# Two-layer transformer trunk with attention, convolution, pooling and routed expert feed-forward

A Trainium2 kernel in raw Bass, and a series of changes to it. Each change is traced through the code, then its result is given.

The kernel runs two mixing layers (attention, gated convolution and windowed pooling), a dense feed-forward after layer 0, and a routed mixture of experts for the last layer. Weights stream by DMA through a ring of five slots, extended to seven for the experts, while the tensor engine works on eight PSUM banks and the scalar and vector engines evacuate the results and, with the Pool engine, transform them. In the trunk, each unit of PSUM work is announced on `psum_ready` and its evacuation on `taken`. In the expert loop, units rotate over banks 0 to 3 with `e_full` and `e_taken`, while the down projection accumulates in banks 4 to 7, announced on `y_ready` and evacuated by the scalar engine with `yT_ready`. Each expert has EU = 13 + ET units, and the waits on `e_full` and `e_taken` are absolute counts of the form e * EU plus an offset.

## The inputs

The reference program's inputs, by name, type and shape:

~~~text
x: float32 [1, 256, 1024]
meta: float32 [16, 1024]
norm_mix: float32 [2, 1024]
w_in: float32 [2, 1024, 5384]
b_in: float32 [2, 5384]
q_norm: float32 [2, 64]
k_norm: float32 [2, 64]
w_attn_o: float32 [2, 512, 1024]
conv_w: float32 [2, 31, 256]
conv_b: float32 [2, 256]
conv_ln_g: float32 [2, 256]
conv_ln_b: float32 [2, 256]
w_conv_o: float32 [2, 256, 1024]
pool_w: float32 [2, 4, 64, 64]
pool_scale: float32 [2, 256]
w_pool_o: float32 [2, 256, 1024]
w_out: float32 [2, 1024, 1024]
norm_ffn: float32 [2, 1024]
w_ff_gate: float32 [1, 1024, 2816]
w_ff_up: float32 [1, 1024, 2816]
w_ff_down: float32 [1, 2816, 1024]
w_router: float32 [1, 1024, 8]
b_router: float32 [1, 8]
w_e_gate: float32 [1, 8, 1024, 3584]
w_e_up: float32 [1, 8, 1024, 3584]
w_e_down: float32 [1, 8, 3584, 1024]
~~~

## The kernel

This version passes the check below. Parts that the changes do not touch are left out, as marked.

~~~python
from contextlib import ExitStack
import numpy as np
import concourse.bass as bass
from concourse import mybir
ALU = mybir.AluOpType
ACT = mybir.ActivationFunctionType
F32 = mybir.dt.float32
I32 = mybir.dt.int32
U32 = mybir.dt.uint32
AX_X = mybir.AxisListType.X
P = 128
BANK = 512
BANKS = 8
def trunk_program(nc, x, meta, norm_mix, w_in, b_in, q_norm, k_norm, w_attn_o, conv_w, conv_b, conv_ln_g,
                  conv_ln_b, w_conv_o, pool_w, pool_scale, w_pool_o, w_out, norm_ffn, w_ff_gate, w_ff_up,
                  w_ff_down, w_router, b_router, w_e_gate, w_e_up, w_e_down, out):
    _, SEQ, D = x.shape
    META = meta.shape[0]
    DEPTH, _, IN_W = w_in.shape
    HD = q_norm.shape[1]
    ATT_W = w_attn_o.shape[1]
    HEADS = ATT_W // HD
    TAPS, CONV_W = conv_w.shape[1:]
    GROUPS, GW = pool_w.shape[1:3]
    POOL_W = GROUPS * GW
    D_FF = w_ff_gate.shape[2]
    EXPERTS, D_FE = w_e_gate.shape[1], w_e_gate.shape[3]
    L = META + SEQ
    assert DEPTH == 2 and SEQ == 2 * P and META == 16 and 2 * HD == P and 2 * GW == P
    KD = D // P
    QT = ATT_W // P
    CT = CONV_W // P
    PT_ = POOL_W // P
    GT = 3 * KD
    FT = D_FF // P
    ET = D_FE // P
    COL_F = 3 * ATT_W
    COL_CONV = COL_F + HEADS
    COL_POOL = COL_CONV + 2 * CONV_W
    COL_GATE = COL_POOL + POOL_W
    PAD_C = TAPS - 1
    PAD_P = 16
    EPS_RMS, EPS_LN = 1e-6, 1e-5
    NEG = -1e30
    TOK = [(0, META), (META, P), (META + P, P)]
    S_COL = {2: (0, L), 1: (L, META + P), 0: (L + META + P, META)}
    SW = L + META + P + META
    WIDTHS = (72, 104, 144, 256)
    SLOTS = SEQ
    assert WIDTHS[-1] == SLOTS
    BW = 4096
    blocks = []
    for l in range(DEPTH):
        def cols(w, c0, n):
            return w[:, c0:c0 + n].rearrange("(k p) n -> p k n", p=P), w.shape[0] // P, n
# ... lines 56 to 75 left out
    RING = 5
    ERING = 7
    index = {b[0]: n for n, b in enumerate(blocks)}
    NB = len(blocks)
    FB = ET // 4
    EB = 3 * FB
    assert EB % ERING == 0
    ESEQ = [("g", 0), ("u", 0)]
# ... lines 84 to 117 left out
    NU = len(order)
    U_PG, U_H, U_Y, U_O = 4, 5, 5 + ET, 9 + ET
    EU = U_O + 4
    ctx = ExitStack()
    with ctx:
        def sb(name, shape, dt=F32):
            return ctx.enter_context(nc.sbuf_tensor(name, shape, dt))
        def sem(name):
            return ctx.enter_context(nc.semaphore(name))
        psum = [ctx.enter_context(nc.psum_tensor(f"bank{i}", [P, BANK], F32)) for i in range(BANKS)]
# ... lines 128 to 151 left out
        WP = PT_ * (PAD_P + L)
# ... lines 153 to 170 left out
        NA = 2 * KD + 3 * QT + 2 * CT + PT_ + GT + 3 * CT + PT_ + 2
        NT = TAPS * CT
# ... lines 173 to 191 left out
        def flat(t):
            return t[:, :, :].rearrange("p a t -> p (a t)")
# ... lines 194 to 272 left out
        N_PAR = [15 + 4, 15 + 4 + 2]
        def tokens_of(l):
            return 0 if l == 0 else META
        def eslot(b, k):
            i = b % ERING
            flat_slot = ring[:, i, :] if i < RING else spare[:, (i - RING) * BW:(i - RING + 1) * BW]
            return flat_slot.rearrange("p (k n) -> p k n", k=k)
        def block_ap(name):
            _, _, k, n = blocks[index[name]]
            return ring[:, index[name] % RING, 0:k * n].rearrange("p (k n) -> p k n", k=k)
        C_MIX, C_FFN = 0, KD
        C_Q = 2 * KD
        C_K = C_Q + QT
        C_V = C_K + QT
        C_CONV = C_V + QT
        C_POOL = C_CONV + 2 * CT
        C_GATE = C_POOL + PT_
        C_CB = C_GATE + GT
        C_LG = C_CB + CT
        C_LB = C_LG + CT
        C_PS = C_LB + CT
        C_QN = C_PS + PT_
        C_KN = C_QN + 1
        assert C_KN + 1 == NA <= P and NT <= P
        def pcol(l, c):
            return par[:, 2 * l, c:c + 1]
        def tap(l, t, c):
            return par[:, 2 * l + 1, CT * t + c:CT * t + c + 1]
# ... lines 301 to 317 left out
        KB = (FT + 7) // 8
        for half in range(2):
            last_unit["ff_down", half, KB - 1] = ("ffd", 4 * half + 3)
            for k in range(KB - 1):
                down_used_at["ff_down", half, k] = half * (KB - 1) + k + 1
        def wait_used(eng, n):
            name = blocks[n][0]
            if name in down_used_at:
                eng.wait_ge(down_used, down_used_at[name])
            else:
                eng.wait_ge(psum_ready, unit[last_unit[name]] + 1)
        last_in_slot = {s: max(n for n in range(NB) if n % RING == s) for s in range(RING)}
        used_before = {s: sum(n % RING == s for n in range(NB)) for s in range(RING)}
        used_before.update({s: 0 for s in range(RING, ERING)})
        def free_unit(eng, name):
            n = unit[name]
            if n >= BANKS:
                eng.wait_ge(taken, n - BANKS + 1)
            return psum[n % BANKS]
        def ready_unit(eng, name):
            eng.wait_ge(psum_ready, unit[name] + 1)
            return psum[unit[name] % BANKS]
        def wait_taken(eng, name):
            eng.wait_ge(taken, unit[name] + 1)
        def wait_etaken(eng, e, u):
            eng.wait_ge(e_taken, e * EU + (u + 2))
        def residual(n, kt):
            return (("x", kt), ("out", 0, kt), ("ffd", kt), ("out", 1, kt))[n]
        def score_tiles(l):
            return (2, 1, 0) if l == 0 else (2, 1)
        def scored(l, h, n):
            return sum(len(score_tiles(i)) * HEADS for i in range(l)) + len(score_tiles(l)) * h + n
        class Steps:
            def __init__(self, eng, semaphore):
                self.eng, self.semaphore, self.n = eng, semaphore, 0
            def did(self, instruction):
                self.n += 1
                instruction.then_inc(self.semaphore, 1)
                return self.n
            def settle(self, n=None):
                self.eng.wait_ge(self.semaphore, self.n if n is None else n)
        block = ctx.enter_context(nc.Block())
        @block.sync
        def _(sp):
            sp.dma_start(xload, x[0].rearrange("(j p) n -> p j n", p=P)).then_inc(s_x, 16)
            sp.dma_start(mload, meta).then_inc(s_x, 16)
            for n, (name, src, k, cols_) in enumerate(blocks):
                if n >= RING:
                    wait_used(sp, n - RING)
                dst = ring[:, n % RING, 0:k * cols_].rearrange("p (k n) -> p k n", k=k)
                sp.dma_start(dst, src).then_inc(slot_full[n % RING], 16)
            def expert_block(e, b):
                kind, i = ESEQ[b]
                if kind == "d":
                    src = w_e_down[0][bass.ds(e, 1), i * BANK:(i + 1) * BANK, :].rearrange("a (k p) n -> p (a k) n", p=P)
                else:
                    w = w_e_gate if kind == "g" else w_e_up
                    src = w[0][bass.ds(e, 1), :, i * BANK:(i + 1) * BANK].rearrange("a (k p) n -> p (a k) n", p=P)
                sp.dma_start(eslot(b, 4 if kind == "d" else KD), src).then_inc(slot_full[b % ERING], 16)
            def wait_expert_block(e, b):
                kind, i = ESEQ[b]
                if kind == "d" and i == FB - 1:
                    sp.wait_ge(y_ready, e * 4 + 4)
                elif kind == "d":
                    sp.wait_ge(e_down_used, e * (FB - 1) + (i + 1))
                else:
                    sp.wait_ge(e_full, e * EU + (U_H + 4 * i + 4))
            for b in range(ERING):
                if b < RING:
                    wait_used(sp, last_in_slot[b])
                else:
                    sp.wait_ge(m_ready, DEPTH * KD)
                expert_block(0, b)
            with sp.Fori(0, EXPERTS - 1) as e:
                for b in range(ERING, EB):
                    wait_expert_block(e, b - ERING)
                    expert_block(e, b)
                for b in range(ERING):
                    wait_expert_block(e, b + EB - ERING)
                    expert_block(e + 1, b)
            for b in range(ERING, EB):
                wait_expert_block(EXPERTS - 1, b - ERING)
                expert_block(EXPERTS - 1, b)
            for n, (j, half) in enumerate((j, half) for j in range(2) for half in range(2)):
                wait_etaken(sp, EXPERTS - 1, U_O + n)
                sp.dma_start(out[0, j * P:(j + 1) * P, half * BANK:(half + 1) * BANK],
                             hacc[:, j, half * BANK:(half + 1) * BANK]).then_inc(s_out, 16)
            sp.wait_ge(s_out, 4 * 16)
        @block.gpsimd
        def _(pool):
            steps = Steps(pool, pool_step)
            for l in range(DEPTH):
                steps.did(pool.memset(pw[:, l], 0.0))
            steps.settle()
            for l in range(DEPTH):
                r = rows[:, 2 * l, :]
                for at, src in ((C_MIX, norm_mix[l]), (C_FFN, norm_ffn[l]), (C_Q, b_in[l, 0:COL_F]),
# ... lines 415 to 427 left out
            pool.dma_start(wr[:, :, :], w_router[0].rearrange("(k p) n -> p k n", p=P)).then_inc(s_par[1], 16)
            pool.dma_start(br_bc[:, :], b_router.broadcast_to([P, EXPERTS])).then_inc(s_par[1], 16)
            pool.memset(ident[:, :], 0.0).then_inc(consts, 1)
            pool.memset(ones[:, :], 1.0).then_inc(consts, 1)
# ... lines 432 to 443 left out
            for l in range(DEPTH):
# ... lines 445 to 448 left out
                wait_taken(pool, ("pool", l, PT_ - 1))
                def shifted(dst, src, n, tiles):
                    steps.settle()
                    steps.did(pool.tensor_tensor(dst[:, tiles, PAD_P:], src[:, tiles, PAD_P:],
                                                 src[:, tiles, PAD_P - n:PAD_P + L - n], ALU.add))
                shifted(psa, ppad, 1, slice(0, 2))
                shifted(psb, psa, 2, slice(0, 2))
                shifted(psa, psb, 4, slice(1, 2))
                shifted(psb, psa, 8, slice(1, 2))
                for g in range(GROUPS):
                    b, c, w = GW * (g % 2), g // 2, 2 ** (g + 1)
                    total = (psa, psb)[g % 2]
                    steps.settle()
                    steps.did(pool.tensor_scalar(poolo[b:b + GW, c, PAD_P:], total[b:b + GW, c, 2 * PAD_P:], 1.0 / w, None, ALU.mult))
                    if l == 0 and g == 0:
                        pool.wait_ge(rcnt_ready, 1)
                    steps.did(pool.tensor_tensor(poolo[b:b + GW, c, 0:PAD_P], total[b:b + GW, c, PAD_P:2 * PAD_P],
                                                 rcnt[b:b + GW, c, :], ALU.mult))
                steps.settle()
                for c in range(PT_):
                    pool.tensor_tensor(poolo[:, c, :], poolo[:, c, :], ppad[:, c, PAD_P:], ALU.subtract).then_inc(pool_mix, 1)
                wait_taken(pool, ("fbc", l, HEADS - 1))
                steps.did(pool.tensor_copy(fbm[:, :, S_COL[1][0]:S_COL[1][0] + S_COL[1][1]], fbm[:, :, 0:S_COL[1][1]]))
                steps.settle()
                steps.did(pool.tensor_copy(fbm[0:META, :, S_COL[0][0]:S_COL[0][0] + META], fbm[0:META, :, 0:META]))
                steps.settle()
                for j, n in ((0, META), (1, P), (2, P)):
                    c0 = S_COL[j][0] + S_COL[j][1] - n
                    v = fbm[0:n, :, c0:c0 + n]
                    if j > 0:
                        pool.wait_ge(fbm_ready, 3 * l + j)
                    pool.affine_select(out=v, in_=v, compare_op=ALU.is_ge, fill=-NEG, base=0,
                                       pattern=[[0, HEADS], [-1, n]], channel_multiplier=1).then_inc(fbm_ready, 1)
                t0 = tokens_of(l)
                for d in range(KD):
                    wait_taken(pool, ("yp", l, d))
                    steps.did(pool.tensor_tensor(mT[:, d, t0:], gates[:, 0, d, t0:], gates[:, 1, d, t0:], ALU.add))
                    steps.settle()
                    pool.tensor_tensor(mT[:, d, t0:], mT[:, d, t0:], gates[:, 2, d, t0:], ALU.add).then_inc(m_ready, 1)
            pool.wait_ge(psum_ready, unit["pv", DEPTH - 1, HEADS - 1] + 1)
            pool.dma_start(gbc, norm_ffn[DEPTH - 1:DEPTH, :].broadcast_to([P, D])).then_inc(s_gbc, 16)
        @block.tensor
        def _(pe):
            def need(name):
                n = index[name]
                pe.wait_ge(slot_full[n % RING], 16 * (n // RING + 1))
            def project(name, w, c0, rhs, kts, t0=0, out_rows=P):
                bank = free_unit(pe, name)
                for kt in range(kts):
                    mm = nc.tensor.matmul(bank[0:out_rows, t0:L], w[:, kt, c0:c0 + P], rhs(kt), start=(kt == 0), stop=(kt == kts - 1))
                mm.then_inc(psum_ready, 1)
            def norm_sum(name, k):
                bank = free_unit(pe, name)
                for kt in range(KD):
                    pe.wait_ge(sq_ready, k * KD + kt + 1)
                    mm = nc.tensor.matmul(bank[:, 0:L], ones[:, :], sq[:, kt, :], start=(kt == 0), stop=(kt == KD - 1))
                mm.then_inc(psum_ready, 1)
# ... lines 506 to 520 left out
            for l in range(DEPTH):
                t0 = tokens_of(l)
                norm_sum(("norm", l), 2 * l)
                def normed(kt, c0=0):
                    return hn[:, kt, c0:]
                def wait_normed(kt):
                    pe.wait_ge(hn_ready, 2 * l * KD + kt + 1)
                    return hn[:, kt, :]
# ... lines 529 to 594 left out
                def gate_tile(g):
                    if g % 4 == 0:
                        need(("gate", l, g // 4))
                    project(("gate", l, g), block_ap(("gate", l, g // 4)), g % 4 * P, lambda kt: hn[:, kt, t0:], KD, t0)
                def scores(h):
                    b, i = HD * (h % 2), h // 2
                    bank = free_unit(pe, ("s", l, h))
                    if h == 0:
                        pe.wait_ge(qk_ready, (l + 1) * 2 * QT)
                    for j in score_tiles(l):
                        a, n = TOK[j]
                        c0, keys = S_COL[j]
                        mm = nc.tensor.matmul(bank[0:n, c0:c0 + keys], qkT[b:b + HD, i, a:a + n], qkT[b:b + HD, QT + i, 0:keys],
                                              start=True, stop=True)
                    mm.then_inc(psum_ready, 1)
# ... lines 610 to 622 left out
                def values(h):
                    b, c = HD * (h % 2), slice(h * HD, (h + 1) * HD)
                    bank = free_unit(pe, ("pv", l, h))
                    wait_taken(pe, ("ptm", l, h))
                    nc.tensor.matmul(bank[b:b + HD, t0:L], vtok[0:META, 0, c], ptm[:, t0:L], start=True, stop=False)
                    nc.tensor.matmul(bank[b:b + HD, META:L], vtok[:, 1, c], pt[:, 0:2 * P], start=False, stop=False)
                    nc.tensor.matmul(bank[b:b + HD, META + P:L], vtok[:, 2, c], pt[:, 2 * P:3 * P], start=False,
                                     stop=True).then_inc(psum_ready, 1)
# ... lines 631 to 651 left out
                def mixed(kt):
                    pe.wait_ge(m_ready, l * KD + kt + 1)
                    return mT[:, kt, t0:]
# ... lines 655 to 659 left out
                if l == 0:
                    norm_sum(("norm", "ffn"), 1)
                    def ffn_normed(kt):
                        pe.wait_ge(hn_ready, KD + kt + 1)
                        return hn[:, kt, :]
# ... lines 665 to 669 left out
                    for half in range(2):
                        banks = []
                        for k in range(KB):
# ... lines 673 to 675 left out
                            for d in range(4):
                                if k == 0:
                                    banks.append(free_unit(pe, ("ffd", 4 * half + d)))
                                for kt in range(ks):
                                    f = 8 * k + kt
                                    if half == 0 and d == 0:
                                        wait_taken(pe, ("ffu", f))
                                    mm = nc.tensor.matmul(banks[d][:, 0:L], w[:, kt, d * P:(d + 1) * P], hidden[:, f, :],
# ... lines 684 to 688 left out
            for n in range(4):
                j, half = n // 2, n % 2
                a = TOK[j + 1][0]
                bank = free_unit(pe, ("htok", n))
                for d in range(4):
                    if j == 0:
                        wait_taken(pe, residual(3, 4 * half + d))
                    tr = nc.tensor.transpose(bank[:, d * P:(d + 1) * P], hT[:, 4 * half + d, a:a + P], ident[:, :])
                tr.then_inc(psum_ready, 1)
            bank = free_unit(pe, ("logit",))
            pe.wait_ge(wrg_ready, 1)
            for j in range(2):
                a = TOK[j + 1][0]
                for kt in range(KD):
                    mm = nc.tensor.matmul(bank[:, j * EXPERTS:(j + 1) * EXPERTS], hT[:, kt, a:a + P], wrg[:, kt, :],
                                          start=(kt == 0), stop=(kt == KD - 1))
            mm.then_inc(psum_ready, 1)
            bank = free_unit(pe, ("pos",))
            pe.wait_ge(mask_ready, 2)
            for c, terms in enumerate((((strict, 0),), ((ones[:, :], 0), (strict, 1)), ((ones[:, :], 0), (ones[:, :], 1)))):
                for n, (lhs, j) in enumerate(terms):
                    mm = nc.tensor.matmul(bank[:, c * EXPERTS:(c + 1) * EXPERTS], lhs, mask[:, j, 0:EXPERTS],
                                          start=(n == 0), stop=(n == len(terms) - 1))
            mm.then_inc(psum_ready, 1)
            pe.wait_ge(routed, 2)
            pe.wait_ge(xs_ready, 1)
            pe.wait_ge(taken, NU)
            def expert(e, width):
                def unit_bank(u):
                    if u < 4:
                        if u == 0:
                            wait_etaken(pe, e, -1)
                    else:
                        wait_etaken(pe, e, u - 4)
                    return psum[u % 4]
                def landed(b):
                    pe.wait_ge(slot_full[b % ERING], e * (16 * (EB // ERING)) + 16 * (used_before[b % ERING] + b // ERING + 1))
                pe.wait_ge(sel_ready, e * 4 + 4)
                for u in range(4):
                    bank = unit_bank(u)
                    for d in range(2):
                        kt = 2 * u + d
                        for j in range(2):
                            mm = nc.tensor.matmul(bank[:, d * SLOTS:d * SLOTS + width], xs[:, j, kt * P:(kt + 1) * P],
                                                  psel[:, j, 0:width], start=(j == 0), stop=(j == 1))
                    mm.then_inc(e_full, 1)
                bank = unit_bank(U_PG)
                tiles = [(s, min(P, width - s * P)) for s in range(-(-width // P))]
                for s, n in tiles:
                    for j in range(2):
                        tr = nc.tensor.transpose(bank[0:n, s * SEQ + j * P:s * SEQ + (j + 1) * P], pgat[:, j, s * P:s * P + n], ident[:, :])
                tr.then_inc(e_full, 1)
                def down(i):
                    b = epos["d", i]
                    landed(b)
                    w = eslot(b, 4)
                    for d in range(KD):
                        for f in range(4):
                            if d == 0:
                                wait_etaken(pe, e, U_H + 4 * i + f)
                            mm = nc.tensor.matmul(psum[4 + d // 2][:, d % 2 * SLOTS:d % 2 * SLOTS + width],
                                                  w[:, f, d * P:(d + 1) * P], act[:, i % 2, f, 0:width],
                                                  start=(i == 0 and f == 0 and d % 2 == 0), stop=(i == FB - 1 and f == 3),
                                                  skip_group_check=True)
                        if i == FB - 1 and d % 2 == 1 and d < KD - 1:
                            mm.then_inc(y_ready, 1)
                    mm.then_inc(y_ready if i == FB - 1 else e_down_used, 1)
                for i in range(FB):
                    bg, bu = epos["g", i], epos["u", i]
                    landed(bg)
                    landed(bu)
                    for f in range(4):
                        bank = unit_bank(U_H + 4 * i + f)
                        for col, b in ((0, bg), (SLOTS, bu)):
                            w = eslot(b, KD)
                            for kt in range(KD):
                                if i == 0 and f == 0 and col == 0:
                                    wait_etaken(pe, e, kt // 2)
                                mm = nc.tensor.matmul(bank[:, col:col + width], w[:, kt, f * P:(f + 1) * P], xg[:, kt, 0:width],
                                                      start=(kt == 0), stop=(kt == KD - 1))
                        mm.then_inc(e_full, 1)
                    if i > 0:
                        down(i - 1)
                down(FB - 1)
                units = [(s, half) for s, n in tiles for half in range(2)]
                for u, (s, half) in enumerate(units):
                    n = tiles[s][1]
                    bank = unit_bank(U_Y + u)
                    for d in range(4):
                        if s == 0:
                            pe.wait_ge(yT_ready, e * 4 + (2 * half + d // 2 + 1))
                        tr = nc.tensor.transpose(bank[0:n, d * P:(d + 1) * P], yT[:, 4 * half + d, s * P:s * P + n], ident[:, :])
                    tr.then_inc(e_full, 1 if u < len(units) - 1 else 5 - len(units))
                for u in range(4):
                    j, half = u // 2, u % 2
                    bank = unit_bank(U_O + u)
                    if u < 2:
                        wait_etaken(pe, e, U_Y + 2 * (len(tiles) - 1) + half)
                    for s, n in tiles:
                        mm = nc.tensor.matmul(bank[:, 0:BANK], pgT[0:n, s, j * P:(j + 1) * P], ytok[0:n, s, half * BANK:(half + 1) * BANK],
                                              start=(s == 0), stop=(s == len(tiles) - 1))
                    mm.then_inc(e_full, 1)
            def by_width(e, tokens, widths):
                if len(widths) == 1:
                    expert(e, widths[0])
                    return
                with pe.If(tokens <= widths[0]):
                    expert(e, widths[0])
                with pe.Else():
                    by_width(e, tokens, widths[1:])
                    pe.nop()
            with pe.Fori(0, EXPERTS) as e:
                tokens = pe.value_load(count[0:1, bass.ds(e, 1)], min_val=0, max_val=SLOTS)
                by_width(e, tokens, WIDTHS)
        @block.scalar
        def _(act_e):
            a_ = nc.scalar.activation
            steps = Steps(act_e, act_step)
            def root(n):
                wait_taken(act_e, (("norm", 0), ("norm", "ffn"), ("norm", 1))[n])
                a_(rms[:, 0, :], rms[:, 0, :], ACT.Sqrt).then_inc(root_ready, 1)
            def squares(n):
                for kt in range(KD):
                    wait_taken(act_e, residual(n, kt))
                    a_(sq[:, kt, :], hT[:, kt, :], ACT.Square).then_inc(sq_ready, 1)
            for l in range(DEPTH):
# ... lines 815 to 817 left out
                for c in range(CT):
                    wait_taken(act_e, ("conv", l, CT + c))
                    a_(conv_in[:, CT + c, :], conv_in[:, CT + c, :], ACT.Sigmoid).then_inc(glu_gate, 1)
                for i in range(2 * QT):
                    wait_taken(act_e, ("qk"[i // QT], l, i % QT))
                    a_(fbm[:, i, 0:L], qkT[:, i, :], ACT.Square).then_inc(qk_sq, 1)
                wait_taken(act_e, ("mean", l))
                for c in range(CT):
                    a_(csq[:, c, :], cy[:, c, :], ACT.Square).then_inc(centred_sq, 1)
                wait_taken(act_e, ("var", l))
                a_(rms[:, 1, :], rms[:, 1, :], ACT.Sqrt).then_inc(ln_root, 1)
                for c in range(CT):
                    act_e.wait_ge(ln_scaled, l * CT + c + 1)
                    a_(csq[:, c, :], cy[:, c, :], ACT.Silu, bias=pcol(l, C_LB + c)).then_inc(conv_act, 1)
                for i in range(2 * QT):
                    wait_taken(act_e, ("qk_ms", l, i))
                    a_(silu[:, i % 2, :], rms[:, i % 2, :], ACT.Sqrt).then_inc(qk_root, 1)
                wait_taken(act_e, ("fg", l))
                steps.did(a_(fga[:, :], fg[:, :], ACT.Abs))
                steps.settle()
                steps.did(a_(fge[:, :], fga[:, :], ACT.Exp, scale=-1.0))
                steps.settle()
                a_(fgl[:, :], fge[:, :], ACT.Ln, bias=ones[:, 0:1]).then_inc(fg_log, 1)
                for h in range(HEADS):
                    s = sc[:, h % 2, :]
                    for n, j in enumerate(score_tiles(l)):
                        m, (c0, keys) = TOK[j][1], S_COL[j]
                        act_e.wait_ge(max_ready, scored(l, h, n) + 1)
                        a_(s[0:m, c0:c0 + keys], s[0:m, c0:c0 + keys], ACT.Exp, bias=nmax[0:m, h % 2, j:j + 1],
                           accum_out=rsum[0:m, h % 2, j:j + 1]).then_inc(exp_ready, 1)
                    act_e.wait_ge(rinv_ready, l * HEADS + h + 1)
                    for j in score_tiles(l):
                        m, (c0, keys) = TOK[j][1], S_COL[j]
                        a_(s[0:m, c0:c0 + keys], s[0:m, c0:c0 + keys], ACT.Copy,
                           scale=rinv[0:m, h % 2, j:j + 1]).then_inc(probs_ready, 1)
                wait_taken(act_e, ("gate", l, GT - 1))
                for d in range(KD):
                    a_(gates[:, :, d, t0:], gates[:, :, d, t0:], ACT.Sigmoid).then_inc(gate_ready, 1)
                if l == 0:
                    squares(1)
                    root(1)
                    for f in range(FT):
                        bank = ready_unit(act_e, ("ffg", f))
                        if f >= 2:
                            wait_taken(act_e, ("ffu", f - 2))
                        a_(silu[:, f % 2, :], bank[:, 0:L], ACT.Silu).then_inc(silu_ready, 1)
            for j in range(2):
                wait_taken(act_e, ("htok", 2 * j + 1))
                if j > 0:
                    act_e.wait_ge(ss_ready, j)
                a_(tok_sq, hacc[:, j, :], ACT.Square, accum_out=ss[:, j:j + 1]).then_inc(ss_ready, 1)
            act_e.wait_ge(sms_ready, 1)
            a_(srt[:, :], sms[:, :], ACT.Sqrt).then_inc(srt_ready, 1)
            act_e.wait_ge(gap_ready, 1)
            a_(pexp[:, :], gap[:, :], ACT.Exp).then_inc(pexp_ready, 1)
            with act_e.Fori(0, EXPERTS) as e:
                for f in range(ET):
                    act_e.wait_ge(e_full, e * EU + (U_H + f + 1))
                    if f >= 2:
                        wait_etaken(act_e, e, U_H + f - 2)
                    a_(esilu[:, f % 2, :], psum[(U_H + f) % 4][:, 0:SLOTS], ACT.Silu).then_inc(e_silu, 1)
                for n in range(4):
                    act_e.wait_ge(y_ready, e * 4 + (n + 1))
                    a_(yT[:, 2 * n:2 * n + 2, :], psum[4 + n][:, :].rearrange("p (d s) -> p d s", d=2), ACT.Copy).then_inc(yT_ready, 1)
        @block.vector
        def _(dve):
            v = nc.vector
            steps = Steps(dve, dve_step)
            freed = [0]
            def frees(name, instruction, count=1):
                assert unit[name] == freed[0], (name, freed[0])
                freed[0] += count
                instruction.then_inc(taken, count)
# ... lines 891 to 893 left out
            steps.did(v.memset(head_ones[:, :], 0.0))
            steps.settle()
            for b in range(2):
                v.memset(head_ones[b * HD:(b + 1) * HD, b * HD:(b + 1) * HD], 1.0).then_inc(zeroed, 1)
            steps.did(v.memset(rsum[:, :, :], 1.0))
            for t in (pos, mask, comb):
                steps.did(v.memset(t[:, :, :], 0.0))
            dve.wait_ge(consts, 12)
            for g in range(GROUPS):
                b = GW * (g % 2)
                steps.did(v.tensor_scalar(rcnt[b:b + GW, g // 2, :], iota_f[b:b + GW, 0:PAD_P], 1.0, 2.0 ** (g + 1), ALU.add, ALU.min))
            steps.settle()
            v.reciprocal(rcnt[:, :, :], rcnt[:, :, :]).then_inc(rcnt_ready, 1)
            for kt in range(KD):
# ... lines 908 to 914 left out
            def norm(name, n, l, gain):
                bank = ready_unit(dve, name)
                frees(name, v.tensor_scalar(rms[:, 0, :], bank[:, 0:L], 1.0 / D, EPS_RMS, ALU.mult, ALU.add))
                dve.wait_ge(root_ready, n + 1)
                steps.did(v.reciprocal(rstd[:, 0, :], rms[:, 0, :]))
                steps.settle()
                for kt in range(KD):
                    v.scalar_tensor_tensor(hn[:, kt, :], hT[:, kt, :], pcol(l, gain + kt), rstd[:, 0, :], ALU.mult, ALU.mult)\
                     .then_inc(hn_ready, 1)
# ... lines 924 to 1002 left out
                def take_gate(g):
                    bank = ready_unit(dve, ("gate", l, g))
                    frees(("gate", l, g), v.tensor_scalar(gates[:, g // KD, g % KD, t0:], bank[:, t0:L], pcol(l, C_GATE + g), None, ALU.add))
                def take_values(h):
                    b = HD * (h % 2)
                    bank = ready_unit(dve, ("pv", l, h))
                    frees(("pv", l, h), v.tensor_copy(attT[b:b + HD, h // 2, t0:], bank[b:b + HD, t0:L]))
# ... lines 1010 to 1053 left out
            steps.did(v.tensor_tensor(wrg[:, :, :], wr[:, :, :],
                                      par[:, 2 * (DEPTH - 1), C_FFN:C_FFN + KD].unsqueeze(2).broadcast_to([P, KD, EXPERTS]), ALU.mult))
            v.tensor_copy(lg[:, :, :], pos[:, :, 0:8]).then_inc(wrg_ready, 1)
            for n in range(4):
                j, half = n // 2, n % 2
# ... lines 1059 to 1076 left out
            steps.did(v.tensor_copy(mif[:, :, :], mi[:, :, :]))
            steps.settle()
            for j in range(2):
                steps.did(v.tensor_scalar(oh0[:, j, :], iota_f[:, 0:EXPERTS], mif[:, j, 0:1], None, ALU.is_equal))
                steps.did(v.tensor_scalar(oh1[:, j, :], iota_f[:, 0:EXPERTS], mif[:, j, 1:2], None, ALU.is_equal))
            steps.settle()
            for j in range(2):
                v.tensor_tensor(mask[:, j, 0:EXPERTS], oh0[:, j, :], oh1[:, j, :], ALU.add).then_inc(mask_ready, 1)
            dve.wait_ge(pexp_ready, 1)
            steps.did(v.tensor_scalar(pden[:, :], pexp[:, :], 1.0, None, ALU.add))
            steps.settle()
            steps.did(v.reciprocal(pr0[:, :], pden[:, :]))
            steps.settle()
            steps.did(v.tensor_tensor(pr1[:, :], pexp[:, :], pr0[:, :], ALU.mult))
            for j in range(2):
                steps.did(v.tensor_scalar(comb[:, j, 0:EXPERTS], oh0[:, j, :], pr0[:, j:j + 1], None, ALU.mult))
            steps.settle()
            for j in range(2):
                v.scalar_tensor_tensor(comb[:, j, 0:EXPERTS], oh1[:, j, :], pr1[:, j:j + 1], comb[:, j, 0:EXPERTS], ALU.mult, ALU.add)\
                 .then_inc(comb_ready, 1)
            bank = ready_unit(dve, ("pos",))
            v.tensor_copy(pos[:, :, 0:EXPERTS], bank[:, 0:2 * EXPERTS].rearrange("p (j e) -> p j e", j=2)).then_inc(routed, 1)
            v.tensor_copy(count[:, :], bank[:, 2 * EXPERTS:3 * EXPERTS]).then_inc(routed, 1)
            dve.wait_ge(s_gbc, 16)
            for j in range(2):
                ins = v.scalar_tensor_tensor(xs[:, j, :], hacc[:, j, :], srs[:, j:j + 1], gbc, ALU.mult, ALU.mult)
                if j == 0:
                    ins.then_inc(xs_ready, 1)
            frees(("pos",), ins)
            dve.wait_ge(routed, 2)
            dve.wait_ge(comb_ready, 2)
            assert freed[0] == NU
            def select(e):
                for dst, src in ((psel, mask), (pgat, comb)):
                    for j in range(2):
                        v.tensor_scalar(dst[:, j, :], iota_f[:, :], pos[:, j, bass.ds(e, 1)], src[:, j, bass.ds(e, 1)],
                                        ALU.is_equal, ALU.mult).then_inc(sel_ready, 1)
            select(0)
            v.tensor_copy(lg[:, :, :], pos[:, :, 0:8]).then_inc(e_taken, 1)
            with dve.Fori(0, EXPERTS) as e:
                def unit_ready(u):
                    dve.wait_ge(e_full, e * EU + (u + 1))
                    return psum[u % 4]
                for u in range(4):
                    bank = unit_ready(u)
                    v.tensor_copy(xg[:, 2 * u:2 * u + 2, :], bank[:, :].rearrange("p (d s) -> p d s", d=2)).then_inc(e_taken, 1)
                bank = unit_ready(U_PG)
                v.tensor_copy(pgT[:, :, :], bank[:, :].rearrange("p (s t) -> p s t", s=2)).then_inc(e_taken, 1)
                for f in range(ET):
                    if f % 4 == 0 and f >= 8:
                        dve.wait_ge(e_down_used, e * (FB - 1) + (f // 4 - 1))
                    bank = unit_ready(U_H + f)
                    dve.wait_ge(e_silu, e * ET + (f + 1))
                    v.tensor_tensor(act[:, f // 4 % 2, f % 4, :], bank[:, SLOTS:2 * SLOTS], esilu[:, f % 2, :], ALU.mult).then_inc(e_taken, 1)
                    if f == ET - 8:
                        select(e + 1)
                for u in range(4):
                    bank = unit_ready(U_Y + u)
                    v.tensor_copy(ytok[:, u // 2, u % 2 * BANK:(u % 2 + 1) * BANK], bank[:, :]).then_inc(e_taken, 1)
                for u in range(4):
                    bank = unit_ready(U_O + u)
                    h = hacc[:, u // 2, u % 2 * BANK:(u % 2 + 1) * BANK]
                    v.tensor_tensor(h, bank[:, :], h, ALU.add).then_inc(e_taken, 1)
_INS = ["x", "meta", "norm_mix", "w_in", "b_in", "q_norm", "k_norm", "w_attn_o", "conv_w", "conv_b", "conv_ln_g",
        "conv_ln_b", "w_conv_o", "pool_w", "pool_scale", "w_pool_o", "w_out", "norm_ffn", "w_ff_gate", "w_ff_up",
        "w_ff_down", "w_router", "b_router", "w_e_gate", "w_e_up", "w_e_down"]
def kernel(**inputs):
# ... lines 1144 to 1147 left out
    for name in _INS:
        a = np.ascontiguousarray(inputs[name])
        arrays[f"in_{name}"] = a
        args.append(nc.dram_tensor(f"in_{name}", a.shape, mybir.dt.from_np(a.dtype), kind="ExternalInput").ap())
    out = nc.dram_tensor("out_y", inputs["x"].shape, F32, kind="ExternalOutput").ap()
# ... lines 1153 to 1156 left out
~~~

## The check

Each version is built for the chip and then run in the instruction-level simulator with its race detector on. The run must end, and the outputs must be finite and agree with the reference within bounds. A version can fail by a data race (a PSUM bank conflict among them), a semaphore race, a deadlock, NaN or inf, wrong values, a read of memory that it has not written, or a refusal by the build. The simulator fills memory that was never written with NaN and refuses most reads of bytes that still belong to an earlier tile.

## Change 1, to the kernel above

~~~diff
--- before.py
+++ after.py
@@ -339,8 +339,6 @@
             return psum[unit[name] % BANKS]
         def wait_taken(eng, name):
             eng.wait_ge(taken, unit[name] + 1)
-        def wait_etaken(eng, e, u):
-            eng.wait_ge(e_taken, e * EU + (u + 2))
         def residual(n, kt):
             return (("x", kt), ("out", 0, kt), ("ffd", kt), ("out", 1, kt))[n]
         def score_tiles(l):
@@ -399,7 +397,7 @@
                 wait_expert_block(EXPERTS - 1, b - ERING)
                 expert_block(EXPERTS - 1, b)
             for n, (j, half) in enumerate((j, half) for j in range(2) for half in range(2)):
-                wait_etaken(sp, EXPERTS - 1, U_O + n)
+                sp.wait_ge(e_taken, EXPERTS * EU - 3 + n)
                 sp.dma_start(out[0, j * P:(j + 1) * P, half * BANK:(half + 1) * BANK],
                              hacc[:, j, half * BANK:(half + 1) * BANK]).then_inc(s_out, 16)
             sp.wait_ge(s_out, 4 * 16)
@@ -717,9 +715,9 @@
                 def unit_bank(u):
                     if u < 4:
                         if u == 0:
-                            wait_etaken(pe, e, -1)
+                            pe.wait_ge(e_taken, e * EU)
                     else:
-                        wait_etaken(pe, e, u - 4)
+                        pe.wait_ge(e_taken, e * EU + (u - 3))
                     return psum[u % 4]
                 def landed(b):
                     pe.wait_ge(slot_full[b % ERING], e * (16 * (EB // ERING)) + 16 * (used_before[b % ERING] + b // ERING + 1))
@@ -745,7 +743,7 @@
                     for d in range(KD):
                         for f in range(4):
                             if d == 0:
-                                wait_etaken(pe, e, U_H + 4 * i + f)
+                                pe.wait_ge(e_taken, e * EU + (U_H + 4 * i + f + 1))
                             mm = nc.tensor.matmul(psum[4 + d // 2][:, d % 2 * SLOTS:d % 2 * SLOTS + width],
                                                   w[:, f, d * P:(d + 1) * P], act[:, i % 2, f, 0:width],
                                                   start=(i == 0 and f == 0 and d % 2 == 0), stop=(i == FB - 1 and f == 3),
@@ -763,7 +761,7 @@
                             w = eslot(b, KD)
                             for kt in range(KD):
                                 if i == 0 and f == 0 and col == 0:
-                                    wait_etaken(pe, e, kt // 2)
+                                    pe.wait_ge(e_taken, e * EU + (kt // 2 + 1))
                                 mm = nc.tensor.matmul(bank[:, col:col + width], w[:, kt, f * P:(f + 1) * P], xg[:, kt, 0:width],
                                                       start=(kt == 0), stop=(kt == KD - 1))
                         mm.then_inc(e_full, 1)
@@ -783,7 +781,7 @@
                     j, half = u // 2, u % 2
                     bank = unit_bank(U_O + u)
                     if u < 2:
-                        wait_etaken(pe, e, U_Y + 2 * (len(tiles) - 1) + half)
+                        pe.wait_ge(e_taken, e * EU + (U_Y + 2 * (len(tiles) - 1) + half + 1))
                     for s, n in tiles:
                         mm = nc.tensor.matmul(bank[:, 0:BANK], pgT[0:n, s, j * P:(j + 1) * P], ytok[0:n, s, half * BANK:(half + 1) * BANK],
                                               start=(s == 0), stop=(s == len(tiles) - 1))
@@ -874,7 +872,7 @@
                 for f in range(ET):
                     act_e.wait_ge(e_full, e * EU + (U_H + f + 1))
                     if f >= 2:
-                        wait_etaken(act_e, e, U_H + f - 2)
+                        act_e.wait_ge(e_taken, e * EU + (U_H + f - 1))
                     a_(esilu[:, f % 2, :], psum[(U_H + f) % 4][:, 0:SLOTS], ACT.Silu).then_inc(e_silu, 1)
                 for n in range(4):
                     act_e.wait_ge(y_ready, e * 4 + (n + 1))
@@ -1112,7 +1110,6 @@
                         v.tensor_scalar(dst[:, j, :], iota_f[:, :], pos[:, j, bass.ds(e, 1)], src[:, j, bass.ds(e, 1)],
                                         ALU.is_equal, ALU.mult).then_inc(sel_ready, 1)
             select(0)
-            v.tensor_copy(lg[:, :, :], pos[:, :, 0:8]).then_inc(e_taken, 1)
             with dve.Fori(0, EXPERTS) as e:
                 def unit_ready(u):
                     dve.wait_ge(e_full, e * EU + (u + 1))
~~~

The change removes `wait_etaken` and the `lg` copy that incremented `e_taken` before the vector engine's expert loop, and writes each former call as a direct wait with a count one lower. Two things are to be checked: whether every rewritten `e_taken` count names the increment of the tile its waiter needs, and whether the first expert's reads and writes are ordered after the routing stage without that copy's increment.

Per expert the vector engine increments `e_taken` 4 times for `xg`, once for `pgT`, ET times for `act`, 4 times for `ytok` and 4 times for `hacc`: 13 + ET, which is EU. Starting from 0, taking unit u of expert e brings the count to e * EU + u + 1. Bank reuse waits for unit u - 4 with u - 3, `down` uses U_H + 4 * i + f + 1, `xg` uses kt // 2 + 1, the output matmuls use U_Y + 2 * (len(tiles) - 1) + half + 1 for `ytok`, and the scalar engine uses U_H + f - 1 for unit U_H + f - 2. The final stores use EXPERTS * EU - 3 + n, and U_O is EU - 4, so n = 3 asks for exactly the total. Each count names its own unit.

At e = 0 the wait of `unit_bank(0)` asks for 0. Before it, PE waits for `routed` 2 and for `taken` NU, whose last increment is the second `xs` instruction. `expert` then waits for `sel_ready` at 4, and `select(0)` makes 2 times 2 increments. Banks, `xs`, `psel` and `pgat` are therefore ordered without the copy.

Verdict: it passes the check.

Result: the version passed the check.

## Change 2, on top of change 1

~~~diff
--- before.py
+++ after.py
@@ -740,6 +740,8 @@
                     b = epos["d", i]
                     landed(b)
                     w = eslot(b, 4)
+                    if i == 0:
+                        pe.wait_ge(yT_ready, e * 4)
                     for d in range(KD):
                         for f in range(4):
                             if d == 0:
@@ -1110,6 +1112,7 @@
                         v.tensor_scalar(dst[:, j, :], iota_f[:, :], pos[:, j, bass.ds(e, 1)], src[:, j, bass.ds(e, 1)],
                                         ALU.is_equal, ALU.mult).then_inc(sel_ready, 1)
             select(0)
+            v.tensor_copy(lg[:, :, :], pos[:, :, 0:8]).then_inc(e_taken, 1)
             with dve.Fori(0, EXPERTS) as e:
                 def unit_ready(u):
                     dve.wait_ge(e_full, e * EU + (u + 1))
~~~

The change makes `down` wait for `yT_ready` at `e * 4` before block 0, and puts back the `lg` copy that increments `e_taken` once before the vector engine's expert loop. Two things are to be checked: whether `yT_ready` at `e * 4` is reached without PE work behind the wait, and whether each direct `e_taken` count still implies that the tile its waiter needs has been taken.

`yT_ready` gains four per expert from the scalar engine, and e * 4 concerns experts before e only. The output transposes of expert e - 1 have already waited for 4 * (e - 1) + 4, so this wait holds up nothing.

The restored copy lifts `e_taken` to 1 before the vector loop, so taking unit u of expert e now brings e * EU + u + 2. The direct waits are still written for e * EU + u + 1, and each passes one unit early. At e = 0, PE fills units 0 to 3 in `psum[0]` to `psum[3]` and then calls `unit_bank(U_PG)`. There u = 4, the bank is again `psum[0]`, and the wait asks for `e * EU + (u - 3)` = 1. The `lg` copy alone satisfies it. PE's `sel_ready` wait covers `select(0)`, which precedes unit 0's copy.

So the `pgat` transposes write `psum[0]` while the vector engine's `xg` copy of unit 0 may still be reading that bank. The Trainium skill's page "PSUM — Partial Sum Buffer" says that a TensorE write and a VectorE read of one bank and quadrant at once collide and that the reader mostly gets wrong data.

Verdict: it fails with a data race.

Result: the version failed with a data race.

~~~text
PsumBankConflict: PSUM bank conflict (core 0): PE WRITE(bank0) and the earlier DVE READ(bank0) both use PSUM bank 0, partitions 0-31, and nothing orders them: the earlier instruction is DVE instruction #656 and engine PE is only synchronized with DVE instructions through #655. Two engines may not access one 2048-byte PSUM bank within the same 32-partition quadrant at the same time, reads included and whether or not their bytes overlap (here partitions 0-127 on DVE and 0-71 on PE): the bank is one single-ported RAM per partition and the hardware does not arbitrate. On trn2 the NEFF runs to completion and NRT reports TRAINIUM_NC_ERROR_TYPE_PSUM_COLLISION (NRT_EXEC_COMPLETED_WITH_ERR, code 1004), a colliding read can return corrupted data and a colliding Activation or DVE write is mostly dropped; measured for every pairing of a PE write, an Activation read or write and a DVE read or write in one block, clean across quadrants and across banks. Order the two with a semaphore wait, or put them on different banks. (neuron-cc's scheduler fences such pairs, in a pass concourse does not run; Tile serializes the accesses to each PSUM bank.)
[cut]
~~~

## Change 3, to the kernel above

~~~diff
--- before.py
+++ after.py
@@ -742,6 +742,8 @@
                     b = epos["d", i]
                     landed(b)
                     w = eslot(b, 4)
+                    if i == 0:
+                        pe.wait_ge(yT_ready, e * 4)
                     for d in range(KD):
                         for f in range(4):
                             if d == 0:
~~~

The change makes `down` wait for `yT_ready` at `e * 4` before the matmuls of block 0, and leaves every other wait as it is. Two things are to be checked: whether `yT_ready` at `e * 4` means that the scalar engine has read banks 4 to 7 of `psum` for all earlier experts, and whether those increments can arrive without any PE instruction behind the wait.

The scalar engine's loop issues one `ACT.Copy` per n, reading `psum[4 + n]` into `yT` and carrying `.then_inc(yT_ready, 1)`. That is four increments per expert, in the order of banks 4 to 7. The Trainium skill's page "PSUM — Partial Sum Buffer" says that an increment attached to an engine instruction fires on its completion and that ScalarE's queue is strict FIFO. A count of e * 4 therefore means that the copy of n = 3 of expert e - 1 and all before it are done, so banks 4 to 7 have been read for every earlier expert.

Each of those copies waits for `y_ready`, incremented in `down(FB - 1)` of its own expert, which PE issues before it starts expert e. The output transposes of expert e - 1 also wait for `yT_ready` at (e - 1) * 4 + (2 * half + d // 2 + 1), and half = 1, d = 3 gives 4 * e. Both halves of tile s = 0 exist for every width in `WIDTHS`. PE thus reaches the new line with its count already met, and at e = 0 the line asks for 0.

Verdict: it passes the check.

Result: the version passed the check.
